# A change to a kernel

A Trainium2 kernel in Tile for eight cores. Each change is traced through the code before it is run; then its result is given, and at the end why.

## The inputs

From the reference program:

~~~python
D_MODEL = 1024
BATCH = 1
SEQ = 256
DEPTH = 2
GRID_W = 64
CTX_LEN = 256
HEAD_DIM = 128
FNET_GROUPS = 4
FNET_GROUP_DIM = 64
FNET_WIDTH = FNET_GROUPS * FNET_GROUP_DIM
GQA_Q_HEADS = 6
GQA_KV_HEADS = 2
GQA_GROUP = GQA_Q_HEADS // GQA_KV_HEADS
AB_IN_WIDTH = FNET_WIDTH + (GQA_Q_HEADS + 2 * GQA_KV_HEADS) * HEAD_DIM
AB_OUT_WIDTH = FNET_WIDTH + GQA_Q_HEADS * HEAD_DIM
ROPE_THETA = 10000.0
Q_BLOCK = 128
NA_HEADS = 8
NA_WIDTH = NA_HEADS * HEAD_DIM
NA_KH = 8
NA_KW = 16
NA_ROWS_PER_BLOCK = Q_BLOCK // GRID_W
NEG_INF = -1e30
N_EXPERTS = 64
TOP_K = 8
EXPERT_DIM = 256
SHARED_DIM = 256
ROUTE_SCALE = 2.5
MOE_BLOCK = 128
DN_ALPHA = (2 * DEPTH) ** 0.25
DN_BETA = (8 * DEPTH) ** -0.25
N_EVEN = (DEPTH + 1) // 2
N_ODD = DEPTH // 2
LN_EPS = 1e-6
RMS_EPS = 1e-6
kernel_name = "hybrid_fourier_gqa_natten_moe_deepnorm"
_drawn_inputs = setup_float32
def setup_float32(seed: int = 0) -> dict:
    key = jax.random.key(0)
    ks = iter(jax.random.split(key, 32))
    D = D_MODEL
    def nrm(shape, scale):
        return jax.random.normal(next(ks), shape, jnp.float32) * scale
    return {
        "x": nrm((BATCH, SEQ, D), 1.0),
        "c": nrm((BATCH, D), 1.0),
        "ctx": nrm((BATCH, CTX_LEN, D), 1.0),
        "c_ctx": nrm((D,), 1.0),
        "w_mod": nrm((DEPTH, D, 6 * D), 0.5 * D ** -0.5),
        "b_mod": nrm((DEPTH, 6 * D), 0.02),
        "ln1_g": 1.0 + nrm((DEPTH, D), 0.05),
        "ln1_b": nrm((DEPTH, D), 0.02),
        "ln2_g": 1.0 + nrm((DEPTH, D), 0.05),
        "ln2_b": nrm((DEPTH, D), 0.02),
        "ab_w_in": nrm((N_EVEN, D, AB_IN_WIDTH), D ** -0.5),
        "ab_w_fnet": nrm((N_EVEN, FNET_GROUPS, FNET_GROUP_DIM, FNET_GROUP_DIM), FNET_GROUP_DIM ** -0.5),
        "ab_q_norm": 1.0 + nrm((N_EVEN, HEAD_DIM), 0.05),
        "ab_k_norm": 1.0 + nrm((N_EVEN, HEAD_DIM), 0.05),
        "ab_w_out": nrm((N_EVEN, AB_OUT_WIDTH, D), AB_OUT_WIDTH ** -0.5 * DN_BETA),
        "na_w_in": nrm((N_ODD, D, 3 * NA_WIDTH), D ** -0.5),
        "na_rpb": nrm((N_ODD, NA_HEADS, 2 * NA_KH - 1, 2 * NA_KW - 1), 0.5),
        "na_w_out": nrm((N_ODD, NA_WIDTH, D), NA_WIDTH ** -0.5 * DN_BETA),
        "moe_w_router": nrm((DEPTH, D, N_EXPERTS), D ** -0.5),
        "moe_bias": nrm((DEPTH, N_EXPERTS), 0.01),
        "moe_w_gate": nrm((DEPTH, N_EXPERTS, D, EXPERT_DIM), D ** -0.5),
        "moe_w_up": nrm((DEPTH, N_EXPERTS, D, EXPERT_DIM), D ** -0.5),
        "moe_w_down": nrm((DEPTH, N_EXPERTS, EXPERT_DIM, D), EXPERT_DIM ** -0.5 * DN_BETA),
        "sh_w_gate": nrm((DEPTH, D, SHARED_DIM), D ** -0.5),
        "sh_w_up": nrm((DEPTH, D, SHARED_DIM), D ** -0.5),
        "sh_w_down": nrm((DEPTH, SHARED_DIM, D), SHARED_DIM ** -0.5 * DN_BETA),
    }
def setup_float32(seed=0):
    import zlib
    import numpy as np
    out = dict(_drawn_inputs(seed))
    spreads = {}
    factors = {'ctx': 3.64, 'ab_q_norm': 8.0, 'ab_k_norm': 8.0, 'na_rpb': 8.0}
    for name, (base, spread) in spreads.items():
        noise = np.random.default_rng([zlib.crc32(name.encode()), seed]).standard_normal(out[name].shape)
        drawn = base * np.exp(spread * noise) if base else spread * noise
        out[name] = __import__('jax').numpy.asarray(drawn.astype(out[name].dtype))
    for name, factor in factors.items():
        out[name] = (out[name] * factor).astype(out[name].dtype)
    return out
def setup_inputs():
    return {k: jnp.asarray(v).astype(jnp.bfloat16) for k, v in setup_float32(0).items()}
~~~

## The kernel

This version passes the check below. Parts that the changes do not touch are left out, as marked.

~~~python
import numpy as np
import ml_dtypes
import concourse.bass as bass
import concourse.tile as tile
from concourse import mybir
F32 = mybir.dt.float32
BF = mybir.dt.bfloat16
I32 = mybir.dt.int32
U32 = mybir.dt.uint32
AF = mybir.ActivationFunctionType
OP = mybir.AluOpType
AX = mybir.AxisListType
RG = [list(range(8))]
CHUNK = 128
ALL8 = ("core_a", "core_b", "hbm")
ALPHA = float((2 * 2) ** 0.25)
SCALE = float(128 ** -0.5)
BF_NP = ml_dtypes.bfloat16
def input_shard_spec():
    return {
        "w_mod": (None, None, ALL8),
        "b_mod": (None, ALL8),
        "moe_w_gate": (None, ALL8, None, None),
        "moe_w_up": (None, ALL8, None, None),
        "moe_w_down": (None, ALL8, None, None),
        "na_rpb": (None, ALL8, None, None),
    }
# ... lines 28 to 87 left out
def kernel(tc, ins, outs):
# ... lines 89 to 92 left out
    with ExitStack() as st:
# ... lines 94 to 98 left out
        wk = phase.enter_context(tc.sbuf_pool(name="wkA", bufs=1))
        wk2 = phase.enter_context(tc.sbuf_pool(name="wkA2", bufs=2))
        psp = st.enter_context(tc.psum_pool(name="psp", bufs=4))
        psg = st.enter_context(tc.psum_pool(name="psg", bufs=1))
        def PS(name="ps"):
            return psp.tile([128, 512], F32, tag="ps", name=name)
        def PSB(name="psb"):
            return psp.tile([128, 1024], BF, tag="ps", name=name)
        def T(shape, dt, name, pool=con, **kw):
            return pool.tile(shape, dt, name=name, **kw)
        mult, add, sub = OP.mult, OP.add, OP.subtract
        V, S, G, P = nc.vector, nc.scalar, nc.gpsimd, nc.tensor
        pid = nc.sync.partition_id()
        pid = nc.sync.snap(pid)
        def after(dma, inst):
            tc.add_manual_dep(dma.ins, inst.ins.name,
                              mybir.DependencyInfo(mybir.DependencyClass.Sync, mybir.DependencyReason.DATA),
                              reason="load order")
        chain, gates, deep = [], [None], [2]
        def bulk(dst, src, gate=None):
            d = nc.sync.dma_start(dst, src)
            if gate is not None:
                gates[0] = gate
            if gates[0] is not None:
                after(d, gates[0])
            if len(chain) >= deep[0]:
                after(d, chain[-deep[0]])
            chain.append(d)
            return d
        vec = T([96, 128], BF, "vec")
        V.memset(vec[:], 0.0)
        ident = T([128, 128], BF, "ident")
# ... lines 131 to 134 left out
        wgu = wpool.tile([128, 8, 4096], BF, name="wgu")
        wdn = wpool.tile([128, 8, 2, 1024], BF, name="wdn")
        def guslot(i, shape):
            a, b = shape[1], int(np.prod(shape[2:]))
            v = wgu[:, i, 0:a * b]
            if len(shape) == 3:
                return v.rearrange("p (a b) -> p a b", a=a)
            return v.rearrange("p (a b c) -> p a b c", a=a, b=shape[2])
# ... lines 143 to 147 left out
        xo = wpool.tile([64, 1024], BF, tag="sdn", name="xo", bufs=1)
# ... lines 149 to 169 left out
        ydram = [[nc.dram_tensor(f"yrows{l}_{i}", [512 // (l + 1) + 128, 1024], BF) for i in range(l + 1)] for l in range(2)]
# ... lines 171 to 176 left out
        bias = T([128, 2, 8, 2, 32], BF, "bias")
# ... lines 178 to 183 left out
        def load_front(gate):
            nc.sync.dma_start(trig[:], tabs["trig"][bass.ds(pid * 128, 128), :].rearrange("p (c d) -> p c d", c=2))
            nc.sync.dma_start(perm[:], tabs["perm"][:, :])
            bulk(win[0][:], wsrc[:, :, 0:512], gate=gate)
            bulk(win[1][:], wsrc[:, :, 512:1024])
            nc.sync.dma_start(ft[:], tabs["ft"][bass.ds(pid * 64, 64), :].rearrange("p (c d) -> p c d", c=8))
            nc.sync.dma_start(bd[:], tabs["bd"][:, :].rearrange("p (c d) -> p c d", c=2))
            nc.sync.dma_start(wfn[:], ins["ab_w_fnet"][0].rearrange("(a g) c d -> (g c) a d", g=2))
# ... lines 192 to 210 left out
        def zero_rows(l, i, gate=None):
            for h in range(2 // (l + 1)):
                bulk(ydram[l][i][h * 256:(h + 1) * 256, :].rearrange("(a p) d -> p a d", p=128),
                     zero[:].unsqueeze(1).broadcast_to([128, 2, 1024]), gate=gate if h == 0 else None)
        def load_shared(l, gate=None):
            gu = wpool.tile([128, 8, 2, 256], BF, tag="sgu", name=f"sgu{l}", bufs=1)
            bulk(gu[:, :, 0, :], ins["sh_w_gate"][l].rearrange("(k p) n -> p k n", p=128), gate=gate)
            bulk(gu[:, :, 1, :], ins["sh_w_up"][l].rearrange("(k p) n -> p k n", p=128))
            dn = wpool.tile([128, 2, 1024], BF, tag="sdn", bufs=1, name=f"sdn{l}")
            bulk(dn[:], ins["sh_w_down"][l].rearrange("(k p) n -> p k n", p=128))
            shw.append((gu, dn))
        def load_gu(l, e, gate=None):
            gu = guslot(e, [128, 8, 2, 256])
            bulk(gu[:, :, 0, :], ins["moe_w_gate"][l, e].rearrange("(k p) n -> p k n", p=128), gate=gate)
            bulk(gu[:, :, 1, :], ins["moe_w_up"][l, e].rearrange("(k p) n -> p k n", p=128))
            moe_w[l].append([gu, None])
        def load_dn(l, e):
            dn = wdn[:, e]
            bulk(dn[:], ins["moe_w_down"][l, e].rearrange("(k p) n -> p k n", p=128))
            moe_w[l][e][1] = dn
        gtiles = [psg.tile([128, 512], F32, tag=f"g{i}", name=f"g{i}") for i in range(2)]
        xtiles = [psg.tile([128, 512], F32, tag=f"x{i}", name=f"x{i}") for i in range(2)]
# ... lines 233 to 245 left out
        warm = T([1, 1], BF, "warm")
# ... lines 247 to 254 left out
        def lnvec(i, l):
            o = 16 + 16 * i + 8 * l
            return vT[:, o:o + 8]
        xoT = T([128, 8, 64], F32, "xoT")
        def x_transpose():
            ps = PSB("xops")
            for k in range(8):
                P.transpose(ps[:, k * 64:(k + 1) * 64], xo[:, k * 128:(k + 1) * 128], ident[0:64, 0:64])
            V.tensor_copy(xoT[:], ps[:, 0:512].rearrange("p (k t) -> p k t", k=8))
# ... lines 264 to 278 left out
        def mod_vecs(l, al):
            mv = T([128, 6, 8, 2], F32, f"mv{l}")
            V.tensor_copy(mv[:].rearrange("p v k s -> p (v k) s"), al[:].rearrange("p r m s -> p (r m) s"))
            V.tensor_scalar(mv[:, 1], mv[:, 1], 1.0, None, add)
            return mv
        def folded(l, mv, vi, i, li, name):
            G_ = T([128, 8, 2], F32, f"G{name}")
            B_ = T([128, 8, 2], F32, f"B{name}")
            V.tensor_tensor(G_[:], mv[:, vi + 1], lnvec(i, li).unsqueeze(2).broadcast_to([128, 8, 2]), mult)
            V.tensor_tensor(B_[:], mv[:, vi + 1], lnvec(i + 1, li).unsqueeze(2).broadcast_to([128, 8, 2]), mult)
            fold_last[:] = [V.tensor_tensor(B_[:], B_[:], mv[:, vi], add)]
            return G_, B_
# ... lines 291 to 301 left out
        def modulate(dst, srct, mv, n_s, w):
            for s in range(n_s):
                sl = slice(s * w, (s + 1) * w)
                tmp = wrk.tile([128, 8, w], F32, tag="modtmp", name="modtmp")
                V.tensor_tensor(tmp[:], srct[:, :, sl], mv[:, 1, :, s:s + 1].broadcast_to([128, 8, w]), mult)
                V.tensor_tensor(dst[:, :, sl], tmp[:], mv[:, 0, :, s:s + 1].broadcast_to([128, 8, w]), add)
# ... lines 308 to 312 left out
        def keep_warm(n, behind):
            for _ in range(n):
                m = P.matmul(xtiles[0][:], lhsT=ident[:], rhs=zero[:, 0:512], start=True, stop=True)
                tc.add_manual_dep(m.ins, behind.ins.name, NoS, reason="order")
            return m
        def project(ps, heads):
            for i, h in enumerate(heads):
                c0 = 256 + 128 * h
                j, o = c0 // 512, c0 % 512
                for k in range(8):
                    P.matmul(ps[:, i * 64:(i + 1) * 64], lhsT=win[j][:, k, o:o + 128], rhs=hoT[:, k, :],
                             start=(k == 0), stop=(k == 7))
        rots = []
        def rope(psv, nh, gain, name):
            g = T([128, 2, nh, 32], F32, f"{name}g", pool=wk)
            V.tensor_scalar(g[:].rearrange("p s h t -> p h s t"), psv.rearrange("p h (s t) -> p h s t", s=2),
                            gain, None, mult)
            rp = PS("rot")
            rots.append(P.matmul(rp[:, 0:nh * 32], lhsT=perm[:], rhs=g[:, 0], start=True, stop=True))
            t1 = T([128, nh, 32], F32, f"{name}t1", pool=wk)
            V.tensor_tensor(t1[:], rp[:, 0:nh * 32].rearrange("p (h t) -> p h t", h=nh),
                            trig[:, 1:2, :].broadcast_to([128, nh, 32]), mult)
            V.tensor_tensor(g[:, 0], g[:, 0], trig[:, 0:1, :].broadcast_to([128, nh, 32]), mult)
            return g, t1
# ... lines 337 to 355 left out
        kall = wpool.tile([128, 8, 2, 64], BF, tag="wm", name="kall", bufs=1)
# ... lines 357 to 368 left out
        vfa = wpool.tile([64, 8, 512], BF, tag="sgu", name="vfa", bufs=1)
# ... lines 370 to 385 left out
        psq = PS("psq")
# ... lines 387 to 410 left out
        nmx = T([96, 4], F32, "nmx", pool=wk)
        views, lastv = [], [None]
        def inorder(m):
            if lastv[0] is not None:
                tc.add_manual_dep(m.ins, lastv[0].ins.name, NoS, reason="order")
            lastv[0] = m
            return m
        for i in range(4):
            s, g = i // 2, i % 2
            ps = (gtiles + [xtiles[1], PS("sc") if i == 3 else None])[i]
            n = 512 if s == 0 else 256
            kv = kall[:, :, g, :] if s == 0 else kall[:, :, g, 32:64]
            o = ps[0:96, 0:n]
            P.matmul(o, lhsT=qT[:, s, 3 * g:3 * g + 3, :].rearrange("p h t -> p (h t)"), rhs=kv, start=True, stop=True)
            views.append(o)
            pbs.append(T([96, 8, 64], BF, f"pb{g}", pool=wk) if s == 0 else pctx[g])
        def prob(i):
            return pbs[i][:] if i < 2 else pbs[i][:, :, 32:64]
        def peak(i):
            inorder(V.tensor_reduce(nmx[:, i:i + 1], views[i], axis=AX.X, op=OP.max))
            inorder(V.tensor_tensor(nmx[:, i:i + 1], nmx[:, i:i + 1], nrq[:, i:i + 1], mult))
            return S.activation(prob(i), views[i].rearrange("p (r t) -> p r t", r=8), AF.Exp, bias=nmx[:, i:i + 1],
                                scale=rq[:, i:i + 1], accum_out=sums[:, i:i + 1])
        def normed(i):
            inorder(V.reciprocal(rsums[:, i:i + 1], sums[:, i:i + 1]))
            if i != 2:
                inorder(V.tensor_scalar(prob(i), prob(i), rsums[:, i:i + 1], None, mult))
            else:
                G.tensor_scalar(prob(i), prob(i), rsums[:, i:i + 1], None, mult)
        peak(0)
# ... lines 441 to 445 left out
        normed(2)
        fcp = PS("fc")
        for cc_ in range(2):
            for r in range(8):
                fcm = P.matmul(fcp[:, cc_ * 128:(cc_ + 1) * 128], lhsT=vfa[:, r, 256 + cc_ * 128:256 + (cc_ + 1) * 128],
                               rhs=ft[:, r, :], start=(r == 0), stop=(r == 7))
        fA = wk.tile([128, 2, 128], BF, name="fA")
        S.copy(fA[:], fcp[:, 0:256].rearrange("p (a b) -> p a b", a=2))
        psr = gtiles[0]
        flipm = P.matmul(psr[:], lhsT=flip[:], rhs=raw[:].rearrange("p a b c -> p (a b c)"), start=True, stop=True)
        tc.add_manual_dep(flipm.ins, fcm.ins.name, NoS, reason="order")
        keep_warm(2, flipm)
        def fnet_out(cc_):
            p2 = PS("fd")
            P.matmul(p2[:, 0:64], lhsT=mm[:, cc_, 0, :], rhs=fA[:, cc_, 0:64], start=True, stop=False)
            P.matmul(p2[:, 0:64], lhsT=mm[:, cc_, 1, :], rhs=fA[:, cc_, 64:128], start=False, stop=True)
            S.copy(oT[:, cc_, :], p2[:, 0:64])
        ptss = []
        def p_trans(i):
            pt = PSB("pt")
            for r in range(8):
                m = P.transpose(pt[0:64, r * 96:(r + 1) * 96], pbs[i][:, r, :], ident[0:96, 0:96])
            pts = wk2.tile([64, 8, 96], BF, tag="pts", name="pts", bufs=4)
            pv_ = pt[0:64, 0:768].rearrange("p (a q) -> p a q", a=8)
            if i < 1:
                inorder(V.tensor_copy(pts[:], pv_))
            else:
                inorder(V.tensor_copy(pts[:, 0:4], pv_[:, 0:4]))
                S.copy(pts[:, 4:8], pv_[:, 4:8])
            ptss.append(pts)
            return m
        def weigh(i):
            s, g = i // 2, i % 2
            po = PS("po")
            for r in range(8):
                P.matmul(po[:, 0:96], lhsT=vfa[:, r, g * 128:(g + 1) * 128], rhs=ptss[i][:, r, :],
                         start=(r == 0), stop=(r == 7))
            S.copy(oT[:, 2 + 3 * g:5 + 3 * g, s * 32:(s + 1) * 32], po[:, 0:96].rearrange("p (h t) -> p h t", h=3))
        keep_warm(2, p_trans(0))
        normed(3)
        keep_warm(2, p_trans(1))
        weigh(0)
        p_trans(2)
        weigh(1)
        fnet_out(0)
        p_trans(3)
        fnet_out(1)
        weigh(2)
        weigh(3)
        S.activation(warm[:], oT[0:1, 7, 63:64], AF.Sqrt, scale=0.0)
        def softmax_rows(sview, np_, n, scale, last):
            mx = wk2.tile([128, 1], F32, tag="mx", name="mx")[0:np_]
            V.tensor_reduce(mx[:], sview, axis=AX.X, op=OP.max)
            nm = wk2.tile([128, 1], F32, tag="nm", name="nm")[0:np_]
            V.tensor_scalar(nm[:], mx[:], -scale, None, mult)
            sm = wk2.tile([128, 1], F32, tag="sm", name="sm")[0:np_]
            pe = wk2.tile([128, n], F32, tag=f"pe{n}", name="pe")[0:np_]
            S.activation(pe[:], sview, AF.Exp, bias=nm[:], scale=scale, accum_out=sm[:])
            if last:
                S.activation(warm[:], sm[0:1, :], AF.Sqrt, scale=0.0)
            rsm = wk2.tile([128, 1], F32, tag="rsm", name="rsm")[0:np_]
            V.reciprocal(rsm[:], sm[:])
            pb_ = wk2.tile([128, n], BF, tag=f"pb{n}", name="pbf")[0:np_]
            V.tensor_scalar(pb_[:], pe[:], rsm[:], None, mult)
            return pb_
        def follow(name):
            last = nc.cur_bb.bb.instructions[-1]
            m = G.memset(T([1, 1], BF, name)[:], 0.0)
            tc.add_manual_dep(m.ins, last.name, NoS, reason="behind the send")
            return m
        def proj_out(w, oT_, nt):
            pvs = [PS("yps")[:, 0:4 * nt].rearrange("p (k t) -> p k t", k=4) for _ in range(2)]
            for dk in range(8):
                for c_ in range(8):
                    P.matmul(pvs[dk // 4][:, dk % 4, :], lhsT=w[:, c_, dk * 128:(dk + 1) * 128], rhs=oT_[:, c_, :],
                             start=(c_ == 0), stop=(c_ == 7))
            return pvs
        def layernorm(yv, xres, mv, gi, nt, ns, dst, g, b, nxt=None, wait=0, behind=None):
            w = nt // ns
            z = wrk.tile([128, 8, nt], F32, tag=f"z{nt}", name="z", bufs=1)
            zz = wrk.tile([128, 8, 2, nt], BF, tag=f"zz{nt}", name="zz", bufs=1)
            ps = PS("lnps")
            for hf in range(2):
                kk = slice(4 * hf, 4 * hf + 4)
# ... lines 530 to 538 left out
            mean = wrk.tile([128, nt], F32, tag=f"mean{nt}", name="mean", bufs=1)
            mc = V.tensor_copy(mean[:], ps[:, 0:nt])
            if behind is not None:
                tc.add_manual_dep(mc.ins, behind.ins.name, NoS, reason="order")
            var = wrk.tile([128, nt], F32, tag=f"var{nt}", name="var", bufs=1)
            V.tensor_tensor(var[:], mean[:], mean[:], mult)
            V.scalar_tensor_tensor(var[:], ps[:, nt:2 * nt], 1e-6, var[:], add, sub)
            rstd = wrk.tile([128, nt], F32, tag=f"rstd{nt}", name="rstd", bufs=1)
            V.tensor_scalar(var[:], var[:], 1e-6, None, OP.max)
            sd = wrk.tile([128, nt], F32, tag=f"sd{nt}", name="sd", bufs=1)
            S.activation(sd[:], var[:], AF.Sqrt)
            if nxt is not None:
                S.activation(warm[:], sd[0:1, 0:1], nxt)
            V.tensor_tensor(z[:], z[:], mean[:].unsqueeze(1).broadcast_to([128, 8, nt]), sub)
            zg = wrk.tile([128, 8, nt], F32, tag=f"xn{nt}", name="zg", bufs=1)
            n2 = g.shape[2]
            def per_stream(v):
                return v.unsqueeze(3).broadcast_to([128, 8, n2, nt // n2])
            def split(v):
                return v.rearrange("p k (s t) -> p k s t", s=n2)
            rb = rstd[:].unsqueeze(1).broadcast_to([128, 8, nt])
            V.tensor_tensor(split(zg[:]), split(z[:]), per_stream(g), mult)
            V.reciprocal(rstd[:], sd[:])
            V.tensor_tensor(zg[:], zg[:], rb, mult)
            dm = V.tensor_tensor(split(dst[:]), split(zg[:]), per_stream(b), add)
            zm = V.tensor_tensor(z[:], z[:], rb, mult)
            tc.add_manual_dep(zm.ins, dm.ins.name, NoS, reason="order")
            xn = z
            return xn
        def affine(dst, xn, g, b, nt, ns, eng=None):
            eng = eng or V
            w = nt // ns
            for s in range(ns):
                sl = slice(s * w, (s + 1) * w)
                tmp = wrk.tile([128, 8, w], F32, tag=f"aff{w}", name="aff", bufs=1)
                eng.tensor_tensor(tmp[:], xn[:, :, sl], g(s).broadcast_to([128, 8, w]), mult)
                eng.tensor_tensor(dst[:, :, sl], tmp[:], b(s).broadcast_to([128, 8, w]), add)
        def gather_tok(src, nt, name):
            al = T([128, 8, 8, nt], BF, name, pool=wk, tag="tok8")
            with tc.collective(replica_groups=RG, shared_outs=[al[:]], sems=1) as cc:
                (rv,) = cc.sems
                inc = cc.remote_dma_broadcast_einops(al[:], src[:], remote_sem=rv, repeat="R p k t -> S p R k t")
                cc.wait_inc(rv, inc, acquire=[al[:]])
            return al
        def moe(l, h2f, nt, more=None, tail_loads=None, done_hook=None, rs_hook=None):
            NT = 8 * nt
            rtab = rtab2[:, l]
            NC = NT // 128
            h2 = T([128, 8, nt], BF, f"h2_{l}")
            V.tensor_copy(h2[:], h2f[:])
            early = (lambda shape, tag, name: wpool.tile(shape, BF, tag=tag, name=name, bufs=1)) if l == 0 else (
                lambda shape, tag, name: T(shape, BF, name, pool=wk))
            lo = early([128, 8, nt], "sgu", f"h2lo{l}")
            V.tensor_tensor(lo[:], h2f[:], h2[:], sub)
            def shared():
                sgu = shw[l][0]
                pgs = PS("shg")
                for j in range(2):
                    for hc in range(2):
                        for k in range(8):
                            shm = P.matmul(pgs[:, (2 * j + hc) * nt:(2 * j + hc + 1) * nt], lhsT=sgu[:, k, j, hc * 128:(hc + 1) * 128],
                                         rhs=h2[:, k, :], start=(k == 0), stop=(k == 7))
                if l == 0:
                    mine1.append(mod_mine(1)[0])
                keep_warm(6 if l == 0 else 9, shm)
                ssl = T([128, 2 * nt], BF, f"ssl{l}", pool=wk)
                S.activation(ssl[:], pgs[:, 0:2 * nt], AF.Silu)
                sact = T([128, 2, nt], BF, f"sact{l}", pool=wk)
                V.tensor_tensor(sact[:].rearrange("p a t -> p (a t)"), ssl[:], pgs[:, 2 * nt:4 * nt], mult)
                return sact
            ps = PSB("htp")
            for k in range(8):
                P.transpose(ps[0:nt, k * 128:(k + 1) * 128], h2[:, k, :], ident[:])
            htok = early([nt, 1024], "sdn", f"htok{l}")
            S.copy(htok[:, 0:512], ps[0:nt, 0:512])
            V.tensor_copy(htok[:, 512:1024], ps[0:nt, 512:1024])
            ht = wpool.tile([128, NC, 1024], BF, tag="wm", name=f"ht{l}", bufs=1)
            gall = T([8, NC, 8, 16], BF, f"gall{l}")
            with tc.collective(replica_groups=RG, shared_outs=[ht[:], gall[:]], sems=2) as cc:
                inc0 = cc.remote_dma_broadcast_einops(ht[:], htok[:], remote_sem=cc.sems[0], repeat="R (c t) d -> S (R t) c d", sizes={"c": NC})
                ps = PS("rt")
                for j, hh in enumerate((h2, lo)):
                    for k in range(8):
                        P.matmul(ps[0:nt, 0:64], lhsT=hh[:, k, :], rhs=wr[l][:, k, :], start=(j == 0 and k == 0), stop=(j == 1 and k == 7))
                sc = T([nt, 64], F32, f"sc{l}")
                S.activation(sc[:], ps[0:nt, 0:64], AF.Tanh, scale=0.5)
                V.tensor_scalar(sc[:], sc[:], 0.5, 0.5, mult, add)
                se = T([nt, 64], F32, f"se{l}")
                V.tensor_tensor(se[:], sc[:], ebias[l][0:nt], add)
                t8 = T([nt, 8], F32, f"t8{l}")
                V.max(t8[:], se[:])
                mr = T([nt, 64], F32, f"mr{l}")
                V.match_replace(mr[:], t8[:], se[:], -1e30)
                V.tensor_tensor(mr[:], mr[:], se[:], OP.not_equal)
                V.tensor_tensor(sc[:], sc[:], mr[:], mult)
                sm = T([nt, 1], F32, f"gsm{l}")
                V.tensor_reduce(sm[:], sc[:], axis=AX.X, op=add)
                V.reciprocal(sm[:], sm[:])
                gt = T([nt, 64], BF, f"gt{l}")
                V.tensor_scalar(gt[:], sc[:], sm[:], 2.5, mult, mult)
                ps = PSB("gtp")
                gtp = P.transpose(ps[0:64, 0:nt], gt[:], ident[0:nt, 0:nt])
                keep_warm(5 if l == 0 else 6, gtp)
                gT = T([64, nt], BF, f"gT{l}")
                V.tensor_copy(gT[:], ps[0:64, 0:nt])
# ... lines 644 to 648 left out
            gv = gall[:].rearrange("p c r t -> p (c r t)")
            pg_ = PSB("gaT")
            for c_ in range(NC):
                P.transpose(pg_[:, c_ * 8:(c_ + 1) * 8], gv[:, c_ * 128:(c_ + 1) * 128], ident[0:8, 0:8])
            pgv = pg_[:, 0:8 * NC].rearrange("p (a b) -> p a b", a=NC)
            mk = T([128, NC, 8], BF, f"mk{l}", pool=wk)
            mi = V.tensor_scalar(mk[:], pgv, 0.0, None, OP.is_gt)
            V.tensor_copy(rtab[:, 0:NC, :, 3], pgv)
            pp = PS("posT")
            for c_ in range(NC):
                for j in range(c_ + 1):
                    P.matmul(pp[:, c_ * 8:(c_ + 1) * 8], lhsT=(tri if j == c_ else one1)[:], rhs=mk[:, j, :],
                             start=(j == 0), stop=(j == c_))
            cps = PS("cnt")
            for c_ in range(NC):
                cntm = P.matmul(cps[:, 0:8], lhsT=one1[:], rhs=mk[:, c_, :], start=(c_ == 0), stop=(c_ == NC - 1))
# ... lines 665 to 670 left out
            NY = len(yds)
            def onehot(pos, eng=V):
                A = wk2.tile([128, NC, 128], BF, tag="oneh", name="oneh", bufs=6)
                for c_ in range(NC):
                    eng.tensor_scalar(A[:, c_, :], iota[:], pos(c_), None, OP.is_equal)
                return A
            def spread(e):
                A = wk2.tile([128, NC, 128], BF, tag="oneg", name="oneg", bufs=1)
                for c_ in range(NC):
                    p_, g_ = (posxb[:, c_:c_ + 1], gx[:, c_:c_ + 1]) if e == 8 else (posT[:, c_, e:e + 1], gate32[:, c_, e:e + 1])
                    m = V.tensor_scalar(A[:, c_, :], iota[:], p_, g_, OP.is_equal, mult)
                    tc.add_manual_dep(m.ins, trs[-1].ins.name, NoS, reason="order")
                ps = PSB("spr")
                for c_ in range(NC):
                    P.transpose(ps[:, c_ * 128:(c_ + 1) * 128], A[:, c_, :], ident[:])
                B = T([128, NC * 128], BF, f"spread{l}_{e}", pool=wk)
                V.tensor_copy(B[:], ps[:, 0:NC * 128])
                return B
            def slots(ohs, rhss, name):
                n = len(ohs)
                pl = PS("pl")
                for j in range(n):
                    for c_ in range(NC):
                        P.matmul(pl[:, 4 * j:4 * j + 4], lhsT=ohs[j][:, c_, :], rhs=rhss[j](c_), start=(c_ == 0), stop=(c_ == NC - 1))
                lf = T([128, n, 4], F32, f"lf{name}", pool=wk)
                V.tensor_copy(lf[:].rearrange("p a b -> p (a b)"), pl[:, 0:4 * n])
                V.scalar_tensor_tensor(lf[:, :, 0], lf[:, :, 2], base[:, 2 * l + 1:2 * l + 2], lf[:, :, 0], mult, add)
                si = T([128, n], U32, f"si{name}", pool=wk)
                V.scalar_tensor_tensor(si[:], lf[:, :, 0], base[:, 2 * l:2 * l + 1], lf[:, :, 1], add, add)
                return [(si[:, j:j + 1], lf[:, j, 3:4]) for j in range(n)]
            def tr(A, reg=None):
# ... lines 702 to 708 left out
                xa = wk2.tile([128, 4, 128], BF, tag="xTa", name="xTa", bufs=2)
                xb = wk2.tile([128, 4, 128], BF, tag="xTb", name="xTb", bufs=2)
# ... lines 711 to 713 left out
            def up(x, gu, reg=None):
# ... lines 715 to 722 left out
                sl_ = wk2.tile([128, 256], BF, tag="silu", name="silu")
                S.activation(sl_[:], pg[:, 0:256], AF.Silu)
                act = wk2.tile([128, 2, 128], BF, tag="act", name="act")
                upv[:] = [V.tensor_tensor(act[:].rearrange("p a t -> p (a t)"), sl_[:], pg[:, 256:512], mult)]
                return act
            def down(act, dn, si=None, ga=None, yd=None):
                ob = wgu[:, 1, len(lasts) * 1024:(len(lasts) + 1) * 1024] if si is None else wk2.tile([128, 1024], BF, tag="ob", name="ob", bufs=3)
# ... lines 730 to 776 left out
            NX, NL = 9 - l, 3 - l
# ... lines 778 to 793 left out
            nc.tensor.move_shape(regs[0:2], [[(1, n)] for n in ns_[0:2]])
            def route(es):
                pos = [(lambda c_: posxb[:, c_:c_ + 1]) if e == 8 else (lambda c_, e=e: posT[:, c_, e:e + 1]) for e in es]
                new = [onehot(p, G if l == 0 and es[0] == 2 else V) for p in pos]
                ohs.extend(new)
                near = [(e, A) for e, A in zip(es, new) if e < NX - NL]
                def rest():
                    if near:
                        lists.extend(slots([A for _, A in near], [lambda c_, e=e: rtab[:, c_, e, :] for e, _ in near], f"{l}_{es[0]}"))
                    sprs.extend(spread(e) for e in es if e >= NX - NL)
                return rest
# ... lines 805 to 820 left out
            def xcopy(dst, src, behind):
                m = V.tensor_copy(dst, src)
                tc.add_manual_dep(m.ins, behind.ins.name, NoS, reason="order")
# ... lines 824 to 842 left out
            def combine():
                banks = xtiles + gtiles
                parts = [(c_, h) for c_ in range(NC) for h in range(2)]
                for n, (c_, h) in enumerate(parts):
                    bk = banks[n % 4]
                    for j in range(NL):
                        P.matmul(bk[:], lhsT=sprs[j][:, c_ * 128:(c_ + 1) * 128],
                                 rhs=lasts[j][:, h * 512:(h + 1) * 512], start=(j == 0), stop=(j == NL - 1))
                    (V.tensor_copy if n % 2 else S.copy)(sums_[c_][:, h * 512:(h + 1) * 512], bk[:])
            with tc.collective(replica_groups=RG, shared_outs=[rs], sems=NY + NC) as cc:
# ... lines 853 to 858 left out
                with tc.If(fl > 0):
                    with tc.For_i(0, 8) as ei:
# ... lines 861 to 864 left out
                        for ch in range(1, NT // CHUNK):
                            pf = wk2.tile([128, NC, 1], F32, tag="pf", name="pf", bufs=1)
                            V.tensor_scalar(pf[:], posT[:, :, bass.ds(ei, 1)], -float(CHUNK * ch), None, add)
                            rf = wk2.tile([128, NC, 4], BF, tag="rf", name="rf", bufs=1)
                            V.tensor_copy(rf[:], rtab[:, 0:NC, bass.ds(ei, 1), :].rearrange("p a b c -> p (a b) c"))
                            A = onehot(lambda c_: pf[:, c_, :])
# ... lines 871 to 885 left out
                for ins_ in nc.cur_bb.bb.instructions[n0:]:
                    tc.add_manual_dep(ins_, scats[-1].ins.name,
# ... lines 888 to 891 left out
                for i, (o, t, _) in enumerate(jobs):
                    cc.wait_inc(cc.sems[i], incs[i], acquire=[rs[o:o + t]])
            S.activation(warm[:], rs[0:1, 0, 0:1], AF.Sqrt, scale=0.0)
            for dk in range(8):
                o = pss_[dk // 4][:, dk % 4 * nt:(dk % 4 + 1) * nt]
# ... lines 897 to 900 left out
        for qc in range(2):
            bt = wk2.tile([128, 4, 64], F32, tag="bt", name="bt")
            inorder(V.tensor_tensor(bt[:], rawf[:, qc], msk[:, 0:1, :].broadcast_to([128, 4, 64]), mult))
            V.tensor_tensor(bt[:], bt[:], msk[:, 1:2, :].broadcast_to([128, 4, 64]), add)
            V.tensor_copy(bias[:, qc, :, 0, :], bt[:].rearrange("p a (b c) -> p (a b) c", c=32))
        yv = proj_out(wout, oT, 64)
        mv, G2, B2 = mv0, G2_0, B2_0
        h2 = T([128, 8, 64], F32, "h2f_0")
        xn = layernorm(yv, xoT, mv, 2, 64, 2, h2, G2[:], B2[:], AF.Silu, 8)
        x1 = T([128, 8, 64], F32, "x1_0")
        affine(x1, xn, lambda s: lnvec(0, 0).unsqueeze(2), lambda s: lnvec(1, 0).unsqueeze(2), 64, 1, eng=G)
        phase.close()
        wk = phase.enter_context(tc.sbuf_pool(name="wkB", bufs=1))
        wk2 = phase.enter_context(tc.sbuf_pool(name="wkB2", bufs=2))
        wout2 = []
        mine1 = []
        wna = []
        def load_e(l, e, gate=None):
            load_gu(l, e, gate=gate)
            load_dn(l, e)
# ... lines 921 to 924 left out
        def load_mod1(hh):
            for h2_ in range(2):
                bulk(wmod[1][hh][:, h2_ * 4:h2_ * 4 + 4, :], src1[:, h2_ * 4:h2_ * 4 + 4, hh * 384:(hh + 1) * 384])
        wm1 = wpool.tile([128, 2, 8, 384], BF, tag="wout", name="wmod1")
        wmod[1] = [wm1[:, i] for i in range(2)]
        def loads_routed(gate):
            for e in range(3, 8):
                load_e(0, e, gate if e == 3 else None)
        def loads_tail():
            load_mod1(0)
            load_mod1(1)
            load_shared(0)
        def loads_rs(gate):
            gates[0] = gate
            wna.append(guslot(6, [128, 8, 3, 128]))
            for j in range(3):
                bulk(wna[0][:, :, j, :], ins["na_w_in"][0].rearrange("(k p) n -> p k n", p=128)[:, :, bass.ds(pid * 128 + j * 1024, 128)])
            for e in range(2):
                load_e(1, e)
        ff = moe(0, h2, 64, loads_routed, loads_tail, rs_hook=loads_rs)
        wo2 = ins["na_w_out"][0].rearrange("(k p) n -> p k n", p=128)
        wout2.append(wpool.tile([128, 8, 1024], BF, tag="wout", name="wout2"))
        for q in range(4):
            bulk(wout2[0][:, 2 * q:2 * q + 2], wo2[:, 2 * q:2 * q + 2])
        def mod_layer1():
            al1 = T([128, 8, 6, 2], F32, "modall1")
            with tc.collective(replica_groups=RG, shared_outs=[al1[:]], sems=1) as cc:
                (rv,) = cc.sems
                inc = cc.remote_dma_broadcast_einops(al1[:], mine1[0][:], remote_sem=rv, repeat="R p m s -> S p R m s")
                cc.wait_inc(rv, inc, acquire=[al1[:]])
            mv1 = mod_vecs(1, al1)
            V.tensor_scalar(mv1[:, 4], mv1[:, 4], 1.0, None, add)
            G2_1, B2_1 = folded(1, mv1, 3, 0, 1, "2_1")
            G3, B3 = folded(1, mv1, 0, 2, 0, "3")
            return mv1, G2_1, B2_1, G3, B3
        mv1, G2_1, B2_1, G3, B3 = mod_layer1()
        b3_last = fold_last[0]
        hl = T([128, 8, 64], BF, "hl")
        xn = layernorm(ff, x1, mv, 5, 64, 2, hl, G3[:], B3[:], AF.Exp, 34, behind=b3_last)
        x2l = T([128, 8, 32], F32, "x2l")
        affine(x2l, xn[:, :, 0:32], lambda s: lnvec(2, 0).unsqueeze(2), lambda s: lnvec(3, 0).unsqueeze(2), 32, 1)
        wna = wna[0]
        mv, G2, B2 = mv1, G2_1, B2_1
        phase.close()
        wk = phase.enter_context(tc.sbuf_pool(name="wkC", bufs=1))
        wk2 = phase.enter_context(tc.sbuf_pool(name="wkC2", bufs=2))
        ha = gather_tok(hl, 64, "ha")
        hseen = T([1, 1], BF, "hseen")
        hsync = V.tensor_copy(hseen[:], ha[0:1, 0, 0, 0:1])
        for e in range(2, 6):
            load_e(1, e, hsync if e == 2 else None)
            if e == 4:
                zero_rows(1, 0)
                zero_rows(1, 1)
        for qc in range(2):
            P.matmul(gtiles[qc][:], lhsT=ident[:], rhs=bias[:, qc].rearrange("p r s t -> p (r s t)"), start=True, stop=False)
        psq, psk = PS("nq"), PS("nk")
        for k in range(8):
            P.matmul(psq[:, 0:256], lhsT=wna[:, k, 0, :], rhs=ha[:, :, k, 0:32], start=(k == 0), stop=(k == 7))
        for k in range(8):
            P.matmul(psk[:], lhsT=wna[:, k, 1, :], rhs=ha[:, :, k, :], start=(k == 0), stop=(k == 7))
        nq = T([128, 256], BF, "nqs", pool=wk)
        nk_ = T([128, 512], BF, "nks", pool=wk)
        S.mul(nq[:], psq[:, 0:256], SCALE)
        V.tensor_copy(nk_[:], psk[:])
        npT = T([128, 4, 2, 128], BF, "npT", pool=wk)
        nsc = []
        for qc in range(2):
            ps = gtiles[qc]
            P.matmul(ps[:], lhsT=nq[:, qc * 128:(qc + 1) * 128], rhs=nk_[:], start=False, stop=True)
            nsc.append(ps)
        nv = T([128, 4, 128], BF, "nvs", pool=wk)
        psv = PS("nv")
        for k in range(8):
            P.matmul(psv[:], lhsT=wna[:, k, 2, :], rhs=ha[:, :, k, :], start=(k == 0), stop=(k == 7))
        load_e(1, 6)
        load_e(1, 7)
        load_shared(1)
        nvT = T([128, 512], BF, "nvT", pool=wk)
        S.copy(nvT[:], psv[:])
        ps = PSB("nvp")
        for c_ in range(4):
            P.transpose(ps[:, c_ * 128:(c_ + 1) * 128], nvT[:, c_ * 128:(c_ + 1) * 128], ident[:])
        V.tensor_copy(nv[:], ps[:, 0:512].rearrange("p (a b) -> p a b", a=4))
        for qc in range(2):
            ps = nsc[qc]
            pb_ = softmax_rows(ps[:], 128, 512, 1.0, qc == 1)
            pt = PSB("npt")
            for i in range(4):
                P.transpose(pt[:, i * 128:(i + 1) * 128], pb_[:, i * 128:(i + 1) * 128], ident[:])
            V.tensor_copy(npT[:, :, qc, :], pt[:, 0:512].rearrange("p (a q) -> p a q", a=4))
        pso = PS("no")
        for i in range(4):
            P.matmul(pso[:, 0:256], lhsT=nv[:, i, :], rhs=npT[:, i, :, :], start=(i == 0), stop=(i == 3))
        no = T([128, 256], BF, "nosb", pool=wk)
        V.tensor_copy(no[:], pso[:, 0:256])
        oT1 = T([128, 8, 32], BF, "oT1")
        with tc.collective(replica_groups=RG, shared_outs=[oT1[:]], sems=1) as cc:
            (rv,) = cc.sems
            inc = cc.remote_dma_broadcast_einops(oT1[:], no[:], remote_sem=rv, rearrange="R p (S t) -> S p R t")
            cc.wait_inc(rv, inc, acquire=[oT1[:]])
        yv = proj_out(wout2[0], oT1, 32)
        h2 = T([128, 8, 32], F32, "h2f_1")
        xn = layernorm(yv, x2l, mv, 2, 32, 1, h2, G2[:, :, 0:1], B2[:, :, 0:1], AF.Silu, 8)
        x3 = T([128, 8, 32], F32, "x3")
        affine(x3, xn, lambda s: lnvec(0, 1).unsqueeze(2), lambda s: lnvec(1, 1).unsqueeze(2), 32, 1, eng=G)
        phase.close()
        wk = phase.enter_context(tc.sbuf_pool(name="wkD", bufs=1))
        wk2 = phase.enter_context(tc.sbuf_pool(name="wkD2", bufs=2))
        ff = moe(1, h2, 32)
        xf = T([128, 8, 32], BF, "xf")
        layernorm(ff, x3, mv, 5, 32, 1, xf, lnvec(2, 1).unsqueeze(2), lnvec(3, 1).unsqueeze(2), None, 6)
        fin = T([32, 8, 1024], BF, "fin", pool=wpool, tag="wout")
        xr = [wpool.tile([32, 512], BF, tag=("sdn", "sgu")[h], name=f"xr{h}", bufs=1) for h in range(2)]
        with tc.collective(replica_groups=RG, shared_outs=[fin[:]], sems=2) as cc:
            incs = []
            for h in range(2):
                ps = PSB("fin")
                for k in range(4):
                    P.transpose(ps[0:32, k * 128:(k + 1) * 128], xf[:, 4 * h + k, :], ident[:])
                V.tensor_copy(xr[h][:], ps[0:32, 0:512])
                incs.append(cc.remote_dma_broadcast_einops(fin[:, :, h * 512:(h + 1) * 512], xr[h][:], remote_sem=cc.sems[h],
                                                           repeat="R p d -> S p R d"))
            for h in range(2):
# ... lines 1049 to 1052 left out
~~~

## The check

Each version is built for the chip and then run in the instruction-level simulator with its race detector on. The run must end, and the outputs must be finite and agree with the reference within bounds. A version can fail by a data race, a semaphore race, a deadlock, NaN or inf, wrong values, a read of memory that it has not written, or a refusal by the build. The simulator fills memory that was never written with NaN and refuses most reads of bytes that still belong to an earlier tile. Tile gives a tile its slot at its first write; tiles of one tag take their slots in the order in which the code first writes them, while other ready work may be reordered; a deadlock over slots is found when the kernel is built.

## Change 1, to the kernel above

~~~diff
--- before.py
+++ after.py
@@ -493,21 +493,6 @@
         weigh(2)
         weigh(3)
         S.activation(warm[:], oT[0:1, 7, 63:64], AF.Sqrt, scale=0.0)
-        def softmax_rows(sview, np_, n, scale, last):
-            mx = wk2.tile([128, 1], F32, tag="mx", name="mx")[0:np_]
-            V.tensor_reduce(mx[:], sview, axis=AX.X, op=OP.max)
-            nm = wk2.tile([128, 1], F32, tag="nm", name="nm")[0:np_]
-            V.tensor_scalar(nm[:], mx[:], -scale, None, mult)
-            sm = wk2.tile([128, 1], F32, tag="sm", name="sm")[0:np_]
-            pe = wk2.tile([128, n], F32, tag=f"pe{n}", name="pe")[0:np_]
-            S.activation(pe[:], sview, AF.Exp, bias=nm[:], scale=scale, accum_out=sm[:])
-            if last:
-                S.activation(warm[:], sm[0:1, :], AF.Sqrt, scale=0.0)
-            rsm = wk2.tile([128, 1], F32, tag="rsm", name="rsm")[0:np_]
-            V.reciprocal(rsm[:], sm[:])
-            pb_ = wk2.tile([128, n], BF, tag=f"pb{n}", name="pbf")[0:np_]
-            V.tensor_scalar(pb_[:], pe[:], rsm[:], None, mult)
-            return pb_
         def follow(name):
             last = nc.cur_bb.bb.instructions[-1]
             m = G.memset(T([1, 1], BF, name)[:], 0.0)
@@ -606,12 +591,12 @@
                 sact = T([128, 2, nt], BF, f"sact{l}", pool=wk)
                 V.tensor_tensor(sact[:].rearrange("p a t -> p (a t)"), ssl[:], pgs[:, 2 * nt:4 * nt], mult)
                 return sact
-            ps = PSB("htp")
+            hps = [PSB("htp") for _ in range(2)]
             for k in range(8):
-                P.transpose(ps[0:nt, k * 128:(k + 1) * 128], h2[:, k, :], ident[:])
+                P.transpose(hps[k // 4][0:nt, k % 4 * 128:(k % 4 + 1) * 128], h2[:, k, :], ident[:])
             htok = early([nt, 1024], "sdn", f"htok{l}")
-            S.copy(htok[:, 0:512], ps[0:nt, 0:512])
-            V.tensor_copy(htok[:, 512:1024], ps[0:nt, 512:1024])
+            S.copy(htok[:, 0:512], hps[0][0:nt, 0:512])
+            V.tensor_copy(htok[:, 512:1024], hps[1][0:nt, 0:512])
             ht = wpool.tile([128, NC, 1024], BF, tag="wm", name=f"ht{l}", bufs=1)
             gall = T([8, NC, 8, 16], BF, f"gall{l}")
             with tc.collective(replica_groups=RG, shared_outs=[ht[:], gall[:]], sems=2) as cc:
@@ -978,15 +963,18 @@
                 zero_rows(1, 1)
         for qc in range(2):
             P.matmul(gtiles[qc][:], lhsT=ident[:], rhs=bias[:, qc].rearrange("p r s t -> p (r s t)"), start=True, stop=False)
-        psq, psk = PS("nq"), PS("nk")
+        psq = PS("nq")
         for k in range(8):
             P.matmul(psq[:, 0:256], lhsT=wna[:, k, 0, :], rhs=ha[:, :, k, 0:32], start=(k == 0), stop=(k == 7))
-        for k in range(8):
-            P.matmul(psk[:], lhsT=wna[:, k, 1, :], rhs=ha[:, :, k, :], start=(k == 0), stop=(k == 7))
+        nk_ = T([128, 512], BF, "nks", pool=wk)
+        lastv[0] = None
+        for h in range(2):
+            psk = PS("nk")
+            for k in range(8):
+                nkm = P.matmul(psk[:, 0:256], lhsT=wna[:, k, 1, :], rhs=ha[:, 4 * h:4 * h + 4, k, :], start=(k == 0), stop=(k == 7))
+            inorder(V.tensor_copy(nk_[:, 256 * h:256 * h + 256], psk[:, 0:256]))
         nq = T([128, 256], BF, "nqs", pool=wk)
-        nk_ = T([128, 512], BF, "nks", pool=wk)
         S.mul(nq[:], psq[:, 0:256], SCALE)
-        V.tensor_copy(nk_[:], psk[:])
         npT = T([128, 4, 2, 128], BF, "npT", pool=wk)
         nsc = []
         for qc in range(2):
@@ -995,29 +983,39 @@
             nsc.append(ps)
         nv = T([128, 4, 128], BF, "nvs", pool=wk)
         psv = PS("nv")
-        for k in range(8):
-            P.matmul(psv[:], lhsT=wna[:, k, 2, :], rhs=ha[:, :, k, :], start=(k == 0), stop=(k == 7))
+        for c_ in range(4):
+            for k in range(8):
+                P.matmul(psv[:, c_ * 128:(c_ + 1) * 128], lhsT=ha[:, 2 * c_:2 * c_ + 2, k, :], rhs=wna[:, k, 2, :],
+                         start=(k == 0), stop=(k == 7))
         load_e(1, 6)
         load_e(1, 7)
         load_shared(1)
-        nvT = T([128, 512], BF, "nvT", pool=wk)
-        S.copy(nvT[:], psv[:])
-        ps = PSB("nvp")
-        for c_ in range(4):
-            P.transpose(ps[:, c_ * 128:(c_ + 1) * 128], nvT[:, c_ * 128:(c_ + 1) * 128], ident[:])
-        V.tensor_copy(nv[:], ps[:, 0:512].rearrange("p (a b) -> p a b", a=4))
+        no = T([128, 256], BF, "nosb", pool=wk)
+        nm_, es, sms = [], [], []
         for qc in range(2):
-            ps = nsc[qc]
-            pb_ = softmax_rows(ps[:], 128, 512, 1.0, qc == 1)
+            mx = wk2.tile([128, 1], F32, tag="mx", name="mx")
+            inorder(V.tensor_reduce(mx[:], nsc[qc][:], axis=AX.X, op=OP.max))
+            inorder(V.tensor_scalar(mx[:], mx[:], -1.0, None, mult))
+            e_ = wk2.tile([128, 512], F32, tag="pe512", name="pe")
+            sm = wk2.tile([128, 1], F32, tag="sm", name="sm")
+            S.activation(e_[:], nsc[qc][:], AF.Exp, bias=mx[:], accum_out=sm[:])
+            es.append(e_)
+            sms.append(sm)
+        S.copy(nv[:], psv[:].rearrange("p (a b) -> p a b", a=4))
+        S.activation(warm[:], nv[0:1, 0, 0:1], AF.Sqrt, scale=0.0)
+        for qc in range(2):
+            inorder(V.reciprocal(sms[qc][:], sms[qc][:]))
+            pb_ = wk2.tile([128, 512], BF, tag="pb512", name="pbf")
+            inorder(V.tensor_scalar(pb_[:], es[qc][:], sms[qc][:], None, mult))
             pt = PSB("npt")
             for i in range(4):
                 P.transpose(pt[:, i * 128:(i + 1) * 128], pb_[:, i * 128:(i + 1) * 128], ident[:])
             V.tensor_copy(npT[:, :, qc, :], pt[:, 0:512].rearrange("p (a q) -> p a q", a=4))
-        pso = PS("no")
-        for i in range(4):
-            P.matmul(pso[:, 0:256], lhsT=nv[:, i, :], rhs=npT[:, i, :, :], start=(i == 0), stop=(i == 3))
-        no = T([128, 256], BF, "nosb", pool=wk)
-        V.tensor_copy(no[:], pso[:, 0:256])
+        for qc in range(2):
+            pso = PS("no")
+            for i in range(4):
+                P.matmul(pso[:, 0:128], lhsT=nv[:, i, :], rhs=npT[:, i, qc, :], start=(i == 0), stop=(i == 3))
+            (V.tensor_copy if qc else S.copy)(no[:, 128 * qc:128 * qc + 128], pso[:, 0:128])
         oT1 = T([128, 8, 32], BF, "oT1")
         with tc.collective(replica_groups=RG, shared_outs=[oT1[:]], sems=1) as cc:
             (rv,) = cc.sems
~~~

### Trace

1. The hunks in order.
 - Hunk 1 deletes `softmax_rows`, with its tags `mx`, `nm`, `sm`, `pe512`, `rsm`, `pb512`.
 - Hunk 2, in `moe`: one `htp` tile becomes two `hps` tiles of tag `ps` (4 slots), four transposes each.
 - Hunk 3a: the `nk` projection is split into two halves, each in its own `ps` tile. Its copies go through `inorder`, after `lastv[0] = None`.
 - Hunk 3b: `psv` is computed directly in token-major form, with `ha` stationary. `nvT`, the `nvp` tile and four transposes go.
 - Hunk 3c: the softmax is inlined and chained. `nv` is filled by `S.copy`, and the Sqrt `warm` now reads `nv`.
 - Hunk 3d: `pso` is split per `qc` into two tiles, copied by two engines.

2. Removed name. The printed caller of `softmax_rows` was `pb_ = softmax_rows(ps[:], 128, 512, 1.0, qc == 1)`, which is deleted in the same diff. `nvT` and the second `ps` in that place have no printed reader left. `proj_out`, `layernorm` and `moe` define their own `ps`, `sm` and `mean`. No dangling use.

3. Hunk 2, indices. For k=0, `hps[0][0:nt, 0:128]`; k=3, columns 384:512; k=4, `hps[1]` columns 0:128; k=7, 384:512. The old read `ps[0:nt, 512:1024]` held k=4..7, and the new `hps[1][0:nt, 0:512]` holds the same. `htok[:, 512:1024]` receives the same values. Every column read has been written. Each transpose writes 128 even, contiguous bf16 elements, so the word-pair rule for 2-byte transposes in the Trainium skill's PSUM page is met.

4. Does the second `ps` slot starve anything? First writes run htp0, htp1, then `rt`, `gtp`. Each htp is released by one copy, `S.copy` or `V.tensor_copy`, whose only other need is `htok`'s slot, as before. The preceding layernorm tiles (`yps` twice, `lnps`) are released by readers that `h2f` already depends on or that sit beside it in the same layernorm. The release of an htp tile waits on no later tile. Some layernorm lines are left out, but the printed ones hold no tile across this. The two engines now read two different banks instead of one.

5. `nk` halves. `ha` is [128, 8, 8, 64], from `gather_tok` with nt=64. For h=0, `ha[:, 0:4, k, :]` is 4×64=256 columns, tokens 0..255; for h=1, ranks 4..7, tokens 256..511. They land in `psk[:, 0:256]` of two tiles and are copied to `nk_[:, 0:256]` and `nk_[:, 256:512]`. The old order was rank then t over 512 columns, so it is identical. k=0 starts and k=7 stops in each bank. Only columns 0:256 of each tile are read, and both halves of `nk_` are written before the score matmul `rhs=nk_[:]`.

6. Could `inorder` create a cycle, or point to an instruction in another block? Its last earlier use is the `bias` loop, before `moe(0, ...)` with its `tc.If` and `tc.For_i`. `lastv[0] = None` drops that link. The new chain is: copy h0, copy h1, reduce qc0, negate qc0, reduce qc1, negate qc1, reciprocal 0, scale 0, reciprocal 1, scale 1. Data needs go the same way: reduce qc0 needs scores, which need both copies; reciprocal 0 needs Exp 0, which needs negate 0. Nothing earlier in the chain needs a later member. No branch or collective stands between the first and last links. Acyclic.

7. The accumulation in `gtiles[qc]`. The `ident`×`bias` matmul starts and the `nq`×`nk_` matmul has `start=False`. The intervening matmuls go to `ps` tiles, in other banks, so their clears do not touch these bits: the Trainium skill's PSUM page limits the clear to the bank and quadrants written. The partial sums survive.

8. `psv` orientation. The matmul gives lhsT.T @ rhs. For c_=0, `lhsT=ha[:, 0:2, k, :]` has 2×64=128 columns, tokens 0..127, and `rhs=wna[:, k, 2, :]` has 128 value dimensions. The output is [token, d] in `psv[:, 0:128]`; c_=3 covers ranks 6..7 in 384:512. The old path produced [d, token], rounded to bf16, then transposed 128-token chunks to `nv[token, c_, d]`. The new `S.copy` with `p (a b) -> p a b` fills the same layout with one rounding to bf16.

9. Four accumulation groups share one bank in `psv`. Does a later `start=True` destroy an earlier group? c_=0 finishes at k=7 before c_=1 starts, and the clear removes bits, not data. Columns 0:128 are never accumulated again. All 32 matmuls write one bank of one tile, whose accesses Tile keeps in traced order, and TensorE completes matmuls in program order. This closes safely.

10. Is a stationary operand with two free dimensions legal? Its pattern is a step of 512 elements, count 2, then 64 contiguous. It cannot be merged, since k lies between. Partitions come from dim 0 alone. The Trainium skill's SBUF page describes operands as start plus step/count pairs and reports stationary reads with a later step on TensorE, so the hardware accepts it. The printed kernel uses multi-dimensional `rhs`, but its printed `lhsT` views are all two-dimensional. Whether the builder checks `lhsT` rank cannot be read here; this remains the residual doubt. The count, 128, is within the array.

11. Softmax by hand. `mx` becomes the row maximum, then is negated in place. `S.activation(e_[:], ..., AF.Exp, bias=mx[:], accum_out=sm[:])` omits `scale`; `S.activation(sd[:], var[:], AF.Sqrt)` omits it too and takes a plain root, so the default is 1. The old call had scale 1.0. `sm` becomes its reciprocal and multiplies `e_` into `pb_`. The arithmetic is the same.

12. Slots of `wkC2`, with 2 bufs. `mx`, `sm` and `pe512` each have two tiles, those of `pe512` and `sm` live together through `es` and `sms`; `pb512` has two. No third request comes on any of these tags, so none waits. The space shrinks by `nvT`, `nm` and `rsm`.

13. New neighbours on ScalarE: `S.mul(nq)`, Exp 0, Exp 1, `S.copy(nv)`, Sqrt on `warm`. The Sqrt reads `nv[0:1, 0, 0:1]`, which the copy has just written, with scale 0, giving 0. Exp 0 reads bank g0 only after VectorE's reduce of it, through `mx`. VectorE's reduce of g1 meanwhile uses another bank, since `gtiles` have separate tags. Same-bank accesses within a tile are ordered by Tile.

14. `ps` slots after the change: `nq`, `nk`, `nk`, `nv` fill four. npt0 needs `nq` released by `S.mul`; npt1 and no0 need the two `nk` copies; no1 needs `nv` released by `S.copy`. That copy depends only on `psv`. None of these releases waits on a later tile. No slot deadlock.

15. Output. For qc=0, `rhs=npT[:, i, 0, :]` gives [d, 128 queries], copied by ScalarE to `no[:, 0:128]`; qc=1 goes by VectorE to 128:256. The old 256 columns were (qc, q), so they match. The broadcast reads all of `no` and thus depends on both copies.

16. Weighing. No fault appears in values, slots, order or PSUM banks. The riskiest new access is the two-dimensional stationary view `ha[:, 2 * c_:2 * c_ + 2, k, :]`; its 2×64 shape against `psv[:, c_ * 128:(c_ + 1) * 128]` fits, and the `nv` layout follows. The only remaining way to fail is a builder refusal of that view. The forecast is a pass.

Verdict before the run: it passes the check (chance of passing: 90 in 100).

### Result

The version was refused by the build.

~~~text
AssertionError: matmul: the stationary operand (lhsT) lowers to [[4096, 128], [512, 2], [1, 64]], which must be a [K, M] pattern with exactly one free dimension (got 3 dims including the partition dim); slice or rearrange lhsT so its free dims merge (the compiler back end: "RHS AP can only have one free dimension")
~~~

## Trying a fix

Step 10 names this operand and leaves it as its doubt. In `[[4096, 128], [512, 2], [1, 64]]`, 4096 is `ha`'s row, 512 its rank step, 64 its tokens. A repair can lay two ranks side by side; a k-major copy does, in tag `wm`, idle between `ht0` and `ht1`.

~~~diff
--- before.py
+++ after.py
@@ -983,8 +983,10 @@
             nsc.append(ps)
         nv = T([128, 4, 128], BF, "nvs", pool=wk)
+        hv = wpool.tile([128, 8, 8, 64], BF, tag="wm", name="hv", bufs=1)
+        V.tensor_copy(hv[:], ha[:].rearrange("p r k t -> p k r t"))
         psv = PS("nv")
         for c_ in range(4):
             for k in range(8):
-                P.matmul(psv[:, c_ * 128:(c_ + 1) * 128], lhsT=ha[:, 2 * c_:2 * c_ + 2, k, :], rhs=wna[:, k, 2, :],
+                P.matmul(psv[:, c_ * 128:(c_ + 1) * 128], lhsT=hv[:, k, 2 * c_:2 * c_ + 2, :].rearrange("p r t -> p (r t)"), rhs=wna[:, k, 2, :],
                          start=(k == 0), stop=(k == 7))
         load_e(1, 6)
~~~

In `hv` the rank step is 64, so the two free dimensions merge into one of 128 and the token order stays. The copy is 8192 bytes per partition, the size of `ht0`, so tag `wm` does not grow. Its last reads come before `ht1` in program order. The copy needs only `ha`, so it closes no cycle. The remaining risks are a left-out user of `wm` and a second fault hidden by the refusal; both look small. Chance of passing: 87 in 100.

The patched version passed the check.

The pass confirms that merging the stationary view cures the fault and that 8192 bytes in `wm` fit. It was not run on a chip. The patch gives up a direct start on `ha`: the value matmuls wait for one copy. The forecast's "The copy needs only `ha`" is false: `hv` also needs the slot that `ht0` held. That `wm` is "idle" there partly guesses at left-out lines.

## Why change 1 failed

The deciding rule is in the build's message: a stationary operand has exactly one free dimension besides its partitions. Two runs merge into one only when the step between them equals the run's length. Before the change `wna[:, k, 2, :]`, one contiguous run of 128, was stationary, and the split view of `ha` was `rhs`, where this kernel's passing code has such views.

On a chip. The build refuses this version, so no program exists and nothing reaches a chip.

The trace in hindsight. Step 10 went wrong. It derived the exact pattern and said that it cannot be merged, then concluded "so the hardware accepts it" from the Trainium skill's SBUF page, from its general operand form and its measured stationary reads with a later step of one row. Neither shows that a stationary operand may have two free dimensions. The step left that as "residual doubt".

The printed code held a stronger hint: `lhsT=qT[:, s, 3 * g:3 * g + 3, :].rearrange("p h t -> p (h t)")` flattens its stationary view, while `rhs=kv` beside it keeps two free dimensions. That suggests the asymmetry but does not prove it. The patched version gives `hv` the same kind of `rearrange`, and there the two dimensions do merge.

Step 16 named the right access as riskiest and a builder refusal as the only way left to fail, yet set against it only that its shape fits and that the `nv` layout follows, which do not bear on the number of dimensions. Step 2 has a slip without effect: `proj_out` defines `pvs`, and none of `ps`, `sm` and `mean`; its conclusion of no dangling use is not harmed.

To carry over. When a change gives a matmul a new stationary view, as by moving a tensor from `rhs` to `lhsT`, write out its [step, count] pairs and check that the free dimensions merge into one. A legal moving view and a fitting element count do not make a legal stationary view.
